# A change to a kernel

A Trainium2 kernel in raw Bass. Each change is traced through the code before it is run; then its result is given, and at the end why.

## The inputs

From the reference program:

~~~python
D_MODEL = 1024
BATCH = 1
SEQ = 256
DEPTH = 2
GRID_W = 64
CTX_LEN = 256
N_HEADS = 8
N_KV_HEADS = 2
HEAD_DIM = 64
GROUP = N_HEADS // N_KV_HEADS
ATTN_W = N_HEADS * HEAD_DIM
KV_W = N_KV_HEADS * HEAD_DIM
CONV_W = D_MODEL // 2
CONV_K = 3
WINDOW = 128
BLOCK = 128
D_FF = 2816
ROPE_THETA = 10000.0
EPS = 1e-6
N_MOD = 9
NEG_INF = -1e30
PROJ_SIZES = (ATTN_W, KV_W, KV_W, CONV_W, CONV_W, CONV_W, D_MODEL, D_MODEL)
PROJ_W = ATTN_W + 2 * KV_W + 3 * CONV_W + 2 * D_MODEL
kernel_name = 'hybrid_dit_gqa_sink_shortconv_macaron'
_drawn_inputs = setup_inputs
def setup_inputs(seed: int = 0) -> dict:
    key = jax.random.key(seed)
    ks = jax.random.split(key, 20)
    def nrm(k, shape, scale):
        return jax.random.normal(k, shape, jnp.float32) * scale
    return {
        'x': nrm(ks[0], (BATCH, SEQ, D_MODEL), 1.0),
        'c': nrm(ks[1], (BATCH, D_MODEL), 1.0),
        'ctx': nrm(ks[2], (BATCH, CTX_LEN, D_MODEL), 1.0),
        'c_ctx': nrm(ks[3], (D_MODEL,), 1.0),
        'w_ada': nrm(ks[4], (DEPTH, D_MODEL, N_MOD * D_MODEL), 0.5 * D_MODEL ** -0.5),
        'b_ada': nrm(ks[5], (DEPTH, N_MOD * D_MODEL), 0.02),
        'norm_w': 1.0 + nrm(ks[6], (DEPTH, 3, D_MODEL), 0.02),
        'ffn1_wi': nrm(ks[7], (DEPTH, D_MODEL, 2 * D_FF), D_MODEL ** -0.5),
        'ffn1_wo': nrm(ks[8], (DEPTH, D_FF, D_MODEL), D_FF ** -0.5),
        'w_in': nrm(ks[9], (DEPTH, D_MODEL, PROJ_W), D_MODEL ** -0.5),
        'conv_w': nrm(ks[10], (DEPTH, CONV_K, CONV_W), CONV_K ** -0.5),
        'sink': nrm(ks[11], (DEPTH, N_HEADS), 0.5),
        'w_oa': nrm(ks[12], (DEPTH, ATTN_W, D_MODEL), ATTN_W ** -0.5),
        'w_ob': nrm(ks[13], (DEPTH, CONV_W, D_MODEL), CONV_W ** -0.5),
        'w_out': nrm(ks[14], (DEPTH, D_MODEL, D_MODEL), D_MODEL ** -0.5),
        'ffn2_wi': nrm(ks[15], (DEPTH, D_MODEL, 2 * D_FF), D_MODEL ** -0.5),
        'ffn2_wo': nrm(ks[16], (DEPTH, D_FF, D_MODEL), D_FF ** -0.5),
        'final_norm_w': 1.0 + nrm(ks[17], (D_MODEL,), 0.02),
    }
def setup_inputs(seed=0):
    import zlib
    import numpy as np
    out = dict(_drawn_inputs(seed))
    spreads = {}
    factors = {'ctx': 3.357, 'norm_w': 4.582, 'sink': 8.0, 'final_norm_w': 2.88}
    for name, (base, spread) in spreads.items():
        noise = np.random.default_rng([zlib.crc32(name.encode()), seed]).standard_normal(out[name].shape)
        drawn = base * np.exp(spread * noise) if base else spread * noise
        out[name] = __import__('jax').numpy.asarray(drawn.astype(out[name].dtype))
    for name, factor in factors.items():
        out[name] = (out[name] * factor).astype(out[name].dtype)
    return out
~~~

## The kernel

This version passes the check below. Parts that the changes do not touch are left out, as marked.

~~~python
from contextlib import ExitStack
import numpy as np
import concourse.bass as bass
from concourse import mybir
P = 128
F32 = mybir.dt.float32
F32R = mybir.dt.float32r
ALU = mybir.AluOpType
ACT = mybir.ActivationFunctionType
AX_X = mybir.AxisListType.X
D = 1024
DC = D // P
SEQ = 256
CTX = 256
TOK = SEQ + CTX
DEPTH = 2
NMOD = 9
HEADS, KV_HEADS, HD = 8, 2, 64
ATTN_W, KV_W, CONV_W = HEADS * HD, KV_HEADS * HD, D // 2
# ... lines 20 to 24 left out
FC = DFF // P
GROUPS = FC // 2
EPS = 1e-6
SCALE = HD ** -0.5
# ... lines 29 to 36 left out
RING = 4
PIECE = 8 * P
V_NORM, V_CONV, V_FIN, V_C = 0, 48, 72, 80
V_BADA = 96
NVEC = V_BADA + DEPTH * NMOD * DC
def shape_constants():
    d = np.arange(P) % HD
    t = np.arange(SEQ)
    pos = np.where((d < HD // 2)[:, None], (t // GRID_W)[None, :], (t % GRID_W)[None, :]).astype(np.float32)
    inv = (np.float32(10000.0) ** (-(d % (HD // 4)).astype(np.float32) / np.float32(HD // 4))).astype(np.float32)
    ang = (pos * inv[:, None]).astype(np.float32)
    rot = np.zeros((P, P))
    for i in range(P):
        if i % (HD // 2) < HD // 4:
            rot[i + HD // 4, i] = -1.0
        else:
            rot[i - HD // 4, i] = 1.0
# ... lines 54 to 58 left out
SHORT_AT = 112
LEAD = 16
def span(t):
    at = SHORT_AT if t == SEQ else 0
    return slice(at, at + t)
# ... lines 64 to 66 left out
ACT_UNITS = [u for u, k in enumerate(UNITS) if k[0] in "qkcg"]
DVE_UNITS = [u for u, k in enumerate(UNITS) if k[0] in "ub"]
def piece_plan():
    first, n, ways = {}, 0, []
    for l in range(DEPTH):
        for name, count in (("wi1", WI_P), ("wo1", WO_P), ("proj", PROJ_P), ("oa", OA_P), ("ob", OB_P),
                            ("out", OUT_P), ("wi2", WI_P), ("wo2", WO_P)):
            first[name, l] = n
            ways += [4 if name == "proj" and j in (1, 3, 4, 5) else 2 if name == "oa" else 1 for j in range(count)]
            n += count
    at, loaded = [0] * RING, []
    for j, w in enumerate(ways):
        at[j % RING] += 16 * w
        loaded.append(at[j % RING])
    return first, loaded, n
FIRST, LOADED, PIECES = piece_plan()
ADA_BATCHES = ((0, "wi", 2, 4), (0, "wo", 6, 2), (1, "wi", 8, 4), (1, "wo", 12, 2), (2, "wi", 14, 4))
def ada_batch(f, which):
    return next((b for b, (g, w, _, _) in enumerate(ADA_BATCHES) if (g, w) == (f, which)), None)
# ... lines 86 to 88 left out
def ada_ready(u):
    if u < 2:
        return QUARTERS
    return QUARTERS + 2 * (1 + next(b for b, (_, _, first, count) in enumerate(ADA_BATCHES) if first <= u < first + count))
# ... lines 93 to 96 left out
def build(nc, x, c, ctx, c_ctx, w_ada, b_ada, norm_w, ffn1_wi, ffn1_wo, w_in, conv_w, sink, w_oa, w_ob, w_out,
          ffn2_wi, ffn2_wo, final_norm_w, consts, out):
    stack = ExitStack()
    with stack:
        def sb(name, shape, dt=F32):
            return stack.enter_context(nc.sbuf_tensor(name, shape, dt))
        def sem(name):
            return stack.enter_context(nc.semaphore(name))
        X = sb("X", [P, DC, TOK])
        with ExitStack() as r:
            r.enter_context(nc.sbuf_tensor("h_lead", [P, LEAD], F32))
            hH = r.enter_context(nc.sbuf_tensor("hH", [P, DC, TOK], F32R))
            hL = r.enter_context(nc.sbuf_tensor("hL", [P, DC, TOK], F32R))
        with ExitStack() as r:
            nearH = r.enter_context(nc.sbuf_tensor("nearH", [P, DC, TOK], F32R))
            nearL = r.enter_context(nc.sbuf_tensor("nearL", [P, DC, TOK], F32R))
        sb("ada_lead", [P, LEAD])
# ... lines 114 to 118 left out
        T = sb("T", [P, 4, TOK])
        cst = sb("cst", [P, N_CONST])
        VT = sb("VT", [P, NVEC])
        mod = sb("mod", [P, DEPTH * NMOD, DC, 2])
        normA = sb("normA", [P, DC, 2])
        gateH = sb("gateH", [P, DC, 2])
        cact = sb("cact", [P, 2, DC])
        sinkP = sb("sinkP", [P, DEPTH * HEADS])
        sinkN = sb("sinkN", [P, DEPTH * HEADS])
        epsT = sb("epsT", [P, 1])
        root = sb("root", [P, 2, 2, 4])
        stat = sb("stat", [P, 6, 4])
        sel = sb("sel", [P, P // 4])
        sb("to_row", [P, 79])
        with ExitStack() as r:
            acc = r.enter_context(nc.sbuf_tensor("acc", [P, 2, D], F32))
            with ExitStack() as s:
                GH = s.enter_context(nc.sbuf_tensor("GH", [P, FC, TOK], F32R))
                GL = s.enter_context(nc.sbuf_tensor("GL", [P, FC, TOK], F32R))
            with ExitStack() as s:
                acc2 = s.enter_context(nc.sbuf_tensor("acc2", [P, 2, D], F32))
                late_sums = s.enter_context(nc.sbuf_tensor("late_sums", [P, 2, 2, D // 32], F32))
            with ExitStack() as s:
                s.enter_context(nc.sbuf_tensor("products_front", [P, FC - 6, TOK], F32))
                adaA = s.enter_context(nc.sbuf_tensor("adaA", [P, D], F32))
                rowS = s.enter_context(nc.sbuf_tensor("rowS", [P, TOK], F32))
                adaB = s.enter_context(nc.sbuf_tensor("adaB", [P, D], F32))
                s.enter_context(nc.sbuf_tensor("products_mid", [P, 1 + FC - 4, TOK], F32))
                adaC = s.enter_context(nc.sbuf_tensor("adaC", [P, 2, D], F32))
            with ExitStack() as s:
                s.enter_context(nc.sbuf_tensor("before_squares", [P, 36, TOK], F32))
                sqT = s.enter_context(nc.sbuf_tensor("sqT", [P, 4, TOK], F32))
# ... lines 151 to 160 stand in the diff
                YL = mb("YL", [P, CC, TOK], F32R)
                GA = mb("GA", [P, DC, TOK])
                PT = mb("PT", [P, 4, TOK])
                with ExitStack() as s2:
                    GB = s2.enter_context(nc.sbuf_tensor("GB", [P, DC, TOK], F32))
                cC = mb("cC", [P, 2, TOK])
                cU = mb("cU", [P, 2, 2, SEQ + 2])
                cY = mb("cY", [P, 2, TOK])
                ropeT = mb("ropeT", [P, 2, SEQ])
            with ExitStack() as s:
                xin = s.enter_context(nc.sbuf_tensor("xin", [P, 4, D], F32))
                vin = s.enter_context(nc.sbuf_tensor("vin", [P, 3, P], F32))
                ada0a = s.enter_context(nc.sbuf_tensor("ada0a", [P, 4, D], F32))
                s.enter_context(nc.sbuf_tensor("around_rows", [P, 9, P], F32))
                ada0b = s.enter_context(nc.sbuf_tensor("ada0b", [P, 8, D], F32))
# ... lines 176 to 181 stand in the diff
        ps += [scored[:, 0], scored[:, 1], turned[:, 0], turned[:, 1]]
        cosT, sinT = cst[:, 0:SEQ], cst[:, SEQ:2 * SEQ]
        o = 2 * SEQ
        ada0 = [ada0a[:, k] for k in range(4)] + [ada0b[:, k] for k in range(8)] + [xin[:, k] for k in range(4)]
        ada_wi = [adaA[:], adaB[:], adaC[:, 0], adaC[:, 1]]
        ada_wo = [adaW[:, k] for k in range(4)]
        rotM, ident, meanM, mask0, mask1 = (cst[:, o + j * P:o + (j + 1) * P] for j in range(5))
        loaded = [sem(f"loaded{i}") for i in range(RING)]
        hi_done = sem("hi_done")
# ... lines 191 to 224 left out
        rope_mm, rope_done, q_hi, q_lo = sem("rope_mm"), sem("rope_done"), sem("q_hi"), sem("q_lo")
# ... lines 226 to 229 left out
        pv_mm, o_hi, o_lo = sem("pv_mm"), sem("o_hi"), sem("o_lo")
# ... lines 231 to 237 left out
        T_NORM = [TOK, TOK, TOK, TOK, TOK, SEQ, SEQ]
# ... lines 239 to 244 left out
        def norm_half(v, hf):
            return sum(halves(T_NORM[q]) for q in range(v)) + hf
        def h_order(v):
            if not beneath(v):
                return [(m, hf) for m in range(DC) for hf in range(halves(T_NORM[v]))]
            return [(m, hf) for hf in range(2) for m in range(4)] + [(m, hf) for m in range(4, DC) for hf in range(2)]
        def h_count(v, m, hf=None):
            hf = halves(T_NORM[v]) - 1 if hf is None else hf
# ... lines 253 to 258 stand in the diff
            return slice(hf * SEQ, (hf + 1) * SEQ)
        def h_span(v, hf):
            at = hf * SEQ + (SHORT_AT if T_NORM[v] == SEQ else 0)
            return slice(at, at + SEQ)
        def tiles(l):
            return 3 if l == 0 else 2
        def step_count(l, i):
            return (0 if l == 0 else PAIRS * tiles(0)) + i + 1
        def due(l, h, after):
# ... lines 268 to 272 left out
        def out_span(l, j):
            return slice(SEQ, TOK) if j == 2 else span(TOK if l == 0 else SEQ) if l else slice(0, SEQ)
        def chunk_halves(l, name):
            return 2 if name == "wo1" or (l == 0 and name in ("out", "wo2")) else 1
        def wait_chunk(eng, l, name, m, hf=0):
            names = ("wo1", "oa", "ob", "out", "wo2")
# ... lines 279 to 282 left out
            else:
                pieces = {"wo1": WO_P, "oa": OA_P, "ob": OB_P, "out": OUT_P, "wo2": WO_P}[name]
                eng.wait_ge(w_used, FIRST[name, l] + pieces)
        squares = [T[:, m] for m in range(4)] + [sqT[:, m] for m in range(4)]
        first_squares = (T, sqT)
# ... lines 288 to 304 left out
        block = stack.enter_context(nc.Block())
        @block.sync
        def _(sp):
# ... lines 308 to 310 left out
            def first_ada(q):
                for kk, dst in enumerate((ada0a[:], ada0b[:, 0:4]) if q < 2 else (ada0b[:, 4:8], xin[:])):
                    for j in range(2):
                        at, col = j * TOK + q % 2 * SEQ, j * D + q * SEQ
                        sp.dma_start(dst[:, :, at:at + SEQ],
# ... lines 316 to 333 left out
            def ffn_loads(l, name, wi, wo):
                n0 = FIRST["wi" + name, l]
# ... lines 336 to 352 left out
                n0 = FIRST["wo" + name, l]
# ... lines 354 to 358 left out
            for l in range(DEPTH):
                ffn_loads(l, "1", ffn1_wi[l], ffn1_wo[l])
                n0 = FIRST["proj", l]
                wv = w_in[l].rearrange("(k p) n -> p k n", p=P)
                for j in range(18):
# ... lines 364 to 366 left out
                    if kind[0] == "q":
                        n = n0 + j
                        slot_free(n, 0)
                        dst = raw[:, n % RING, :].rearrange("p (k b r d) -> p k b r d", k=4, b=2, r=2)
                        for b in range(2):
                            for r in range(2):
                                col = Q0 + (2 * i + b + 4 * r) * HD
                                sp.dma_start(dst[:, :, b, r, :], wv[:, 4 * kh:4 * kh + 4, col:col + HD]
# ... lines 375 to 381 left out
                for b in range(4):
                    n = FIRST["oa", l] + b
                    slot_free(n, 0)
                    for r in range(2):
                        sp.dma_start(raw[r * HD:(r + 1) * HD, n % RING, :],
                                     w_oa[l, (b + 4 * r) * HD:(b + 4 * r + 1) * HD, :]).then_inc(loaded[n % RING], 16)
                for k in range(4):
                    load_rows(FIRST["ob", l], k, w_ob[l], k)
                for k in range(DC):
                    load_rows(FIRST["out", l], k, w_out[l], k)
# ... lines 392 to 400 left out
        def _(pool):
            def load_ada(b):
# ... lines 403 to 406 left out
                elif which == "wi":
                    pool.wait_ge(w_used, FIRST["wi" + name, f // 2])
                else:
                    pool.wait_ge(w_used, FIRST["wo" + name, f // 2])
# ... lines 411 to 418 left out
            def add_squares(v):
                for hf in range(halves(T_NORM[v])):
                    q = norm_half(v, hf)
                    for i, (m, k) in enumerate(((0, 1), (2, 3), (0, 2)) + (((0, 4),) if beneath(v) else ())):
# ... lines 423 to 431 left out
            for b in range(4):
                pool.wait_ge(sq_done, 2 * b + 2)
                nc.gpsimd.tensor_tensor(T[:, b, 0:SEQ], T[:, b, 0:SEQ], T[:, b, SEQ:TOK], ALU.add).then_inc(sq_four, 1)
# ... lines 435 to 445 left out
        def _(pe):
            mm = nc.tensor.matmul
            def triple(dst, wa, wb, ra, rb, start, stop, group_check=True):
                kw = {} if group_check else {"skip_group_check": True}
                mm(dst, wa, ra, start=start, stop=False, **kw)
                mm(dst, wa, rb, start=False, stop=False, **kw)
                return mm(dst, wb, ra, start=False, stop=stop, **kw)
            def ada_sums(q):
                wait(pe, row_out, q)
                for k in range(DC):
                    if k % 4 == 0:
                        pe.wait_ge(ada0_loaded[2 * q + k // 4], 32)
                    for h in range(2):
                        g = 2 * (k % 2) + h
                        at = h * TOK + q % 2 * SEQ
                        last = mm(ps[5][32 * g:32 * g + 2, 0:SEQ], cact[:, :, k], ada0[8 * (q // 2) + k][:, at:at + SEQ],
                                  start=(k < 2), stop=(k >= DC - 2), skip_group_check=True)
# ... lines 463 to 483 left out
            def opening(n0, v, ts, mids={}, between=None, ahead={}):
# ... lines 485 to 488 left out
                def chunk(js, kk, cols, rows, mid=None, first=None):
                    for j in js:
# ... lines 491 to 493 left out
                        for b in range(2):
                            w = weights(j, kk % 4, b)
                            mm(ps[banks(j) + b][:, cols], wH[:, s, w], h_of(v)[0][:, kk, rows], start=(kk == 0 and cols.start == 0), stop=False,
                               skip_group_check=True)
                            mm(ps[banks(j) + b][:, cols], wL[:, s, w], h_of(v)[0][:, kk, rows], start=False, stop=False,
                               skip_group_check=True)
# ... lines 500 to 510 left out
                if v == 0:
                    for js, kks in (([0, 1], range(4)), ([2, 3], (4, 5)), ([2], (6, 7)), ([3], (6, 7))):
                        for kk in kks:
# ... lines 514 to 516 left out
                            last = chunk(js, kk, slice(0, TOK), slice(0, TOK), first=mids.get(kk))
# ... lines 518 to 530 left out
                for kk in (4, 6):
                    for j in (2, 3):
                        t = ts[j - 2]
                        pe.wait_ge(lo_done, n0 + j + 1)
                        for k in (kk, kk + 1):
                            pe.wait_ge(h_hi, h_count(v, k))
                            last = chunk([j], k, slice(0, t), span(t) if nh == 1 else slice(0, t))
                        if kk == 6:
                            last.then_inc(w_used, 1)
            def columns_piece(n0, j, banks, kh, t, i=0, cs=None, rows=(hH, hL)):
                cs = slice(0, t) if cs is None else cs
                s = (n0 + j) % RING
                pe.wait_ge(lo_done, i * 4 + (n0 + j + 1))
                for k in range(4):
                    kk = 4 * kh + k
                    ws = [slice(k * 2 * P + b * P, k * 2 * P + (b + 1) * P) for b in range(2)]
                    for b, w in enumerate(ws):
                        last = triple(ps[banks + b][:, 0:t], wH[:, s, w], wL[:, s, w], rows[0][:, kk, cs], rows[1][:, kk, cs],
                                      kk == 0, kk == DC - 1, False)
                last.then_inc(w_used, 1)
            def rows_piece(n0, j, k, ra, rb, t, start, stop, i=0, bank_wait=None):
                s = (n0 + j) % RING
                pe.wait_ge(lo_done, i * 4 + (n0 + j + 1))
                for m in range(DC):
                    if bank_wait is not None:
                        bank_wait(m)
                    last = triple(ps[bank_of(m)][:, 0:t], wH[:, s, m * P:(m + 1) * P], wL[:, s, m * P:(m + 1) * P],
                                  ra[:, bass.ds(k, 1), span(t)].rearrange("p a t -> p (a t)") if not isinstance(k, int) else ra[:, k, span(t)],
                                  rb[:, bass.ds(k, 1), span(t)].rearrange("p a t -> p (a t)") if not isinstance(k, int) else rb[:, k, span(t)],
                                  start, stop, False)
                    if stop and m < DC - 1:
                        last.then_inc(acc_mm, 1)
                last.then_inc(w_used, 1)
            def last_rows(n0, k, ra, rb, t, v):
                pe.wait_ge(lo_done, n0 + k + 2)
                nh = halves(t)
                for hf in range(nh):
                    rows = span(t) if nh == 1 else side(hf)
                    for at, m in enumerate(TURN):
                        if hf == 1:
                            pe.wait_ge(x_ready, x_count(v, at, 0))
                        for kk in (k, k + 1):
                            s = (n0 + kk) % RING
                            ws = slice(m * P, (m + 1) * P)
                            last = triple(ps[bank_of(m)][:, side(hf)], wH[:, s, ws], wL[:, s, ws], ra[:, kk, rows],
                                          rb[:, kk, rows], False, kk == k + 1, False)
                        if at < DC - 1 or hf < nh - 1:
                            last.then_inc(acc_mm, 1)
                        if hf == 1 and at == 2:
                            mean_squares(v, 0)
                        if hf == 1 and at == 5:
# ... lines 582 to 598 left out
            def single_sum(v, m):
# ... lines 600 to 607 left out
                for tb in range(2):
                    last = mm(ps[4][:, 2 * tb:2 * tb + 2], squares[m][:, tb * P:(tb + 1) * P], meanM[:, 0:2],
                              start=(m == 0 and tb == 0), stop=(m == 7), skip_group_check=True)
# ... lines 611 to 623 left out
            def keep_busy(n):
                for _ in range(n):
                    mm(ps[0][:, 0:P], ident, cst[:, 0:P], start=True, stop=True, skip_group_check=True)
            def mean_squares(v, hf):
                q = norm_half(v, hf)
                wait(pe, x_ready, x_count(v, DC - 1 if hf else 0, halves(T_NORM[v]) - 1))
                for m in sum_tiles(v):
# ... lines 631 to 634 left out
                    for tb in range(2):
                        cs = slice(hf * SEQ + tb * P, hf * SEQ + (tb + 1) * P)
                        last = mm(ps[norm_bank(hf)][:, 2 * tb:2 * tb + 2], squares[m][:, cs], meanM[:, 0:2],
                                  start=(m == 0 and tb == 0), stop=(m == 6), skip_group_check=True)
                last.then_inc(mean_mm, 1)
            def mean_first(hf, b):
# ... lines 641 to 644 left out
                for tb in range(2):
                    at = 4 * hf + 2 * tb
                    last = mm(ps[4][:, at:at + 2], first_squares[hf][:, b, tb * P:(tb + 1) * P], meanM[:, 0:2],
                              start=(hf == 0 and b == 0 and tb == 0), stop=(b == 3), skip_group_check=True)
                if (hf, b) == (1, 3):
                    last.then_inc(mean_mm, 2)
            def stir(n, bank=7):
                for _ in range(n):
                    mm(ps[bank][:, 0:P], blank, blank, start=True, stop=True, skip_group_check=True)
            def spread_roots(v, hf):
                pe.wait_ge(rms_diag, norm_half(v, hf) + 1 if v > 0 else 2)
                mm(ps[norm_bank(hf)][:, 0:SEQ], meanM, T[:, 2, side(hf)], start=True, stop=True, skip_group_check=True
# ... lines 657 to 659 left out
            def ffn(f, v):
                l, name = f // 2, "12"[f % 2]
                t = T_NORM[v]
                n0 = FIRST["wi" + name, l]
# ... lines 664 to 688 left out
                n0 = FIRST["wo" + name, l]
                if b is not None:
                    pe.wait_ge(ada_out, QUARTERS + 2 * (b + 1))
                def bank_wait(m):
# ... lines 693 to 697 left out
                for j in range(RING):
                    rows_piece(n0, j, j, GH, GL, t, j == 0, False, bank_wait=bank_wait if j == 0 else None)
                with pe.Fori(1, FC // RING) as i:
                    for j in range(RING):
                        rows_piece(n0, j, i * RING + j, GH, GL, t, False, False, i)
                pe.wait_ge(g_lo, 2 * GROUPS * (f + 1))
                last_rows(n0, FC - 2, GH, GL, t, v + 1)
            def rope(l, bi):
                pe.wait_ge(in_c, 48)
                o = (bi + 1) % 5
                pe.wait_ge(proj_act, 26 * l + (1 if bi == 4 else 3 + bi))
                if o >= 2:
                    pe.wait_ge(rope_done, 5 * l + o - 1)
                mm(ps[4 + o % 2][:, 0:SEQ], rotM, T[:, min(bi, 3), 0:SEQ], start=True, stop=True).then_inc(rope_mm, 1)
# ... lines 712 to 717 left out
                        pe.wait_ge(proj_dve, 8 * l + 2 * DVE_UNITS.index(p) + 2)
            def scores(l, i):
                b, j = divmod(i, tiles(l))
                if i == 0:
                    pe.wait_ge(q_lo, 5 * (l + 1))
                    pe.wait_ge(v_turned, l + 1)
                else:
                    pe.wait_ge(p_exp, step_count(l, i - 1))
                keys = slice(0, TOK) if j < 2 else slice(SEQ, TOK)
# ... lines 727 to 737 stand in the diff
                pe.wait_ge(p_norm, step_count(l, i))
                if i > 0:
                    pe.wait_ge(pt_act, step_count(l, i - 1))
                    pe.wait_ge(pt_dve, step_count(l, i - 1))
                    wait(pe, o_lo, weighed_after(l, i - 1))
                for r in range(2):
                    for q in range(4):
                        at = q * P if j < 2 else (q % 2) * CTX + (q // 2) * P
                        last = nc.tensor.transpose(turned[:, r, q * P:(q + 1) * P],
                                                   T[:, 2 * (i % 2) + r, at:at + P], ident)
                last.then_inc(pt_mm, 1)
            def weigh_values(l, i):
# ... lines 750 to 753 left out
                for kb in range(nk):
                    for r in range(2):
                        rows = slice(r * HD, (r + 1) * HD)
                        if j == 2:
                            src, dst = PT[:, 2 * r, kb * CTX:(kb + 1) * CTX], turned[rows, 0, 0:SEQ]
                        else:
                            src = PT[:, 2 * r:2 * r + 2, kb * P:(kb + 1) * P]
                            dst = turned[rows, 0, 0:SEQ].rearrange("p (t q) -> p t q", t=2)
                        last = mm(dst, VT32[:, (2 if j == 2 else 0) + kb, rows], src, start=(kb == 0),
                                  stop=(kb == nk - 1), skip_group_check=True)
                last.then_inc(pv_mm, 1)
            def mixers(l):
                v = 3 * l + 1
                t = TOK if l == 0 else SEQ
                n0 = FIRST["proj", l]
                opening(n0, v, (TOK, t), second_norm(v),
                        (lambda: ada_late(v)) if v == 1 else None)
                for h in range(4, PROJ_P):
# ... lines 772 to 790 left out
                    i = due(l, h, 0)
                    if i is not None:
                        scores(l, i)
                    if kh == 0:
                        unit_banks_free(l, u)
                    columns_piece(n0 + h, 0, 2 * (u % 2), kh, t, rows=h_of(3 * l + 1))
                def oa_bank(m):
                    if m == 0:
                        pe.wait_ge(o_lo, 8 if l == 0 else 12)
# ... lines 800 to 806 stand in the diff
                for k in range(4):
                    rows_piece(FIRST["ob", l] + k, 0, k, YH, YL, t, k == 0, k == 3, bank_wait=ob_bank if k == 0 else None)
                def out_bank(m):
                    pe.wait_ge(ob_out, 8 * l + m + 1)
                for k in range(DC - 2):
                    pe.wait_ge(m_lo, 8 * l + k + 1)
                    rows_piece(FIRST["out", l] + k, 0, k, hH, hL, t, k == 0, False,
                               bank_wait=out_bank if k == 0 else None)
                pe.wait_ge(m_lo, 8 * (l + 1))
                last_rows(FIRST["out", l], DC - 2, hH, hL, t, v + 1)
# ... lines 817 to 819 left out
            for hf, came in enumerate((in_x, in_ctx)):
# ... lines 821 to 852 left out
        def _(act):
            av = nc.scalar.activation
            def hi(n0, j=0, i=0):
# ... lines 856 to 864 left out
                av(wH[:, s, :], raw[:, s, :], ACT.Copy).then_inc(hi_done, 1)
            def square(v, i, hf):
                act.wait_ge(x_ready, x_count(v, i, hf))
                av(squares[i][:, side(hf)], X[:, chunk_at(v, i), side(hf)], ACT.Square).then_inc(sq_done, 1)
            def square_root(v, hf):
                act.wait_ge(mean_mm, norm_half(v, hf) + 1)
                av(root[:, hf, 0], ps[norm_bank(hf)][:, 0:4], ACT.Sqrt, bias=epsT[:, 0:1]).then_inc(rms, 1)
            def shift(v, m, hf):
                act.wait_ge(hp_done, h_count(v, m, hf))
                av(h_of(v)[0][:, m, h_span(v, hf)], T[:, m % 2, side(hf)], ACT.Identity,
                   bias=mod[:, 9 * (v // 3) + 3 * (v % 3), m, hf:hf + 1]).then_inc(h_hi, 1)
            def norm_act(v, n0):
                nh = halves(T_NORM[v])
                if v > 0:
                    if nh == 1:
                        av(stat[:, 0, 0:1], epsT[:], ACT.Sqrt)
                    for m in range(DC):
                        square(v, m, 0)
                        if v == 6 and m in FIN_ACT:
                            av(weighed[:, m, :], X[:, chunk_at(v, m), 0:SEQ], ACT.Copy,
# ... lines 885 to 887 left out
                elif v == 6:
                    square_root(v, 0)
                    for half in (1, 0):
                        act.wait_ge(fin_root, 1)
                        act.wait_ge(fin_T, DC if half == 0 else 4)
                        av(yout[:, 0, half * TOK:(half + 1) * TOK], ps[half][:], ACT.Copy, scale=root[:, 0, 1, 0:1]
# ... lines 894 to 896 left out
                elif v == 0:
                    act.wait_ge(vec_step, 1)
                    av(stat[:, 0, 0:1], epsT[:], ACT.Silu)
                    for hf in range(2):
                        for b in range(4):
                            act.wait_ge(x_ready, 4 * hf + b + 1)
                            av(first_squares[hf][:, b, :].rearrange("p (m t) -> p m t", m=2), X[:, 2 * b:2 * b + 2, side(hf)],
                               ACT.Square).then_inc(sq_done, 2)
                    act.wait_ge(vec_out, 1)
                    av(cact[:].rearrange("p v k -> p (v k)"), VT[:, V_C:V_C + 16], ACT.Silu).then_inc(c_silu, 1)
                    av(stat[:, 0, 1:2], epsT[:], ACT.Sqrt)
                    act.wait_ge(mean_mm, 2)
                    av(root[:, :, 0], ps[4][:, 0:8].rearrange("p (h q) -> p h q", h=2), ACT.Sqrt, bias=epsT[:, 0:1]
# ... lines 910 to 942 left out
            def silu_evac(f, t, i):
                static = isinstance(i, int)
                for b in range(2):
                    act.wait_ge(w_used, i * RING + (FIRST["wi" + "12"[f % 2], f // 2] + 4))
                    wait(act, g_lo, i * 2 + 2 * GROUPS * f)
                    av(T[:, 2 + b, 0:t], ps[2 + b][:, 0:t], ACT.Silu).then_inc(g_silu, 1)
                for b in range(2):
                    act.wait_ge(g_prod, i * 2 + (2 * GROUPS * f + b + 1))
                    if static:
                        dst = GH[:, 2 * i + b, span(t)]
                    else:
                        dst = GH[:, bass.ds(i * 2 + b, 1), span(t)].rearrange("p a t -> p (a t)")
                    av(dst, T[:, 2 + b, 0:t], ACT.Copy).then_inc(g_hi, 1)
            def ffn_act(f, v):
                l, name = f // 2, "12"[f % 2]
                t = T_NORM[v]
                n0 = FIRST["wi" + name, l]
                n0w = n0
                def value_evac(i):
                    for b in range(2):
                        act.wait_ge(w_used, i * RING + (n0w + 3))
                        av(T[:, b, 0:t], ps[b][:, 0:t], ACT.Copy).then_inc(a_out, 1)
# ... lines 965 to 985 left out
                n0 = FIRST["wo" + name, l]
# ... lines 987 to 991 left out
            def mixers_act(l):
                t = TOK if l == 0 else SEQ
                n0 = FIRST["proj", l]
                a0 = 26 * l
                def probs(i):
# ... lines 997 to 999 left out
                    for r in range(2):
                        for q in range(nq):
                            cs = slice(0, TOK) if j < 2 else slice(q * CTX, (q + 1) * CTX)
                            c = r * nq + q
                            av(T[:, 2 * (i % 2) + r, cs], scored[:, r, cs], ACT.Exp, bias=stat[:, 1, c:c + 1], scale=SCALE,
                               accum_out=stat[:, 2, c:c + 1])
                    for r in range(2):
                        h = HEADS * l + b + 4 * r
                        last = av(stat[:, 3, r * nq:(r + 1) * nq], stat[:, 1, r * nq:(r + 1) * nq], ACT.Exp,
                                  bias=sinkP[:, h:h + 1])
                    last.then_inc(p_exp, 1)
                def turned_probs(i):
                    act.wait_ge(pt_mm, step_count(l, i))
                    av(PT[:, i % tiles(l) % 2, :], turned[:, 0, :], ACT.Copy).then_inc(pt_act, 1)
# ... lines 1014 to 1020 stand in the diff
                    banks = [ps[2 * (u % 2) + b] for b in range(2)]
                    if kind == "kv":
                        av(T[:, 3, :], banks[0][:], ACT.Copy).then_inc(proj_act, 1)
                        av(V32[:], banks[1][:], ACT.Copy).then_inc(proj_act, 1)
                    elif kind[0] == "q":
                        for b in range(2):
                            bi = 2 * int(kind[1]) + b
                            if bi == 3:
                                act.wait_ge(q_lo, 5 * l + 1)
                            av(T[:, bi, 0:t], banks[b][:, 0:t], ACT.Copy).then_inc(proj_act, 1)
                    elif kind[0] == "c":
                        if kind == "c1":
                            act.wait_ge(y_lo, 4 * l + 2)
                        for b in range(2):
                            av(cC[:, b, 0:t], banks[b][:, 0:t], ACT.Copy).then_inc(proj_act, 1)
                    else:
# ... lines 1037 to 1040 left out
                        for b in range(2):
                            av(G[:, 2 * (i % 4) + b, 0:t], banks[b][:, 0:t], ACT.Tanh, scale=0.5
                               ).then_inc(proj_act, 1)
                def conv_high(pair):
                    for b in range(2):
                        act.wait_ge(proj_dve, 8 * l + 2 * DVE_UNITS.index(5 + 3 * pair) + b + 1)
                        av(YH[:, 2 * pair + b, span(t)], cY[:, b, 0:t], ACT.Copy).then_inc(y_hi, 1)
# ... lines 1048 to 1050 left out
                for h in range(3, PROJ_P + 1):
# ... lines 1052 to 1054 left out
                        hi(n0 + h + 3)
                    i = due(l, h, 3)
                    if i is not None and i % tiles(l) > 0:
                        head_out(i)
                    i = due(l, h, 2)
                    if i is not None:
                        turned_probs(i)
                    i = due(l, h, 0)
                    if i is not None:
# ... lines 1064 to 1077 stand in the diff
                        unit_evac(h // 2 - 1)
                for n in range(FIRST["oa", l] + 3, FIRST["out", l] + 2):
                    hi(n)
                for m in range(DC):
                    act.wait_ge(ob_sum, 8 * l + m + 1)
                    av(hH[:, m, span(t)], GB[:, m, 0:t], ACT.Copy).then_inc(m_hi, 1)
                    if m in (0, 3):
                        hi(FIRST["out", l] + 2 + m // 3)
                for n in range(FIRST["out", l] + 4, FIRST["out", l] + DC + 2):
# ... lines 1087 to 1095 left out
            norm_act(0, FIRST["wi1", 0])
            for l in range(DEPTH):
                ffn_act(2 * l, 3 * l)
                norm_act(3 * l + 1, FIRST["proj", l])
                mixers_act(l)
                norm_act(3 * l + 2, FIRST["wi2", l])
                ffn_act(2 * l + 1, 3 * l + 2)
                norm_act(3 * l + 3, FIRST["wi1", 1] if l == 0 else None)
        @block.vector
        def _(dve):
            tt, ts, stt = nc.vector.tensor_tensor, nc.vector.tensor_scalar, nc.vector.scalar_tensor_tensor
# ... lines 1107 to 1112 left out
            def lo(n0, j=0, i=0):
# ... lines 1114 to 1117 left out
                tt(wL[:, s, :], raw[:, s, :], wH[:, s, :].bitcast(F32), ALU.subtract).then_inc(lo_done, 1)
# ... lines 1119 to 1122 left out
            def ada_evac(q):
                dve.wait_ge(ada_T, q + 1)
                dst = mod[:, 0:2, 2 * q:2 * q + 2]
# ... lines 1126 to 1128 left out
                tt(dst, part[:, :, :, 0, 0:2], bias, ALU.add).then_inc(ada_part, 1)
                dve.wait_ge(ada_part, q + 1)
                tt(dst, part[:, :, :, 1, 0:2], dst, ALU.add).then_inc(ada_out, 1)
            def batch_evac(b):
# ... lines 1133 to 1135 left out
                at = V_BADA + DC * first
                bias = VT[:, at:at + DC * count].rearrange("p (u k) -> p u k", u=count)
                for v in range(2):
                    tt(mod[:, first:first + count, :, v], part[:, v], bias, ALU.add).then_inc(ada_out, 1)
            def ada_tile(dst, src, n, folded):
# ... lines 1141 to 1144 left out
                for v in range(2):
                    if k == 0:
                        ts(dst[:, v, :], src, cact[:, v, k:k + 1], None, ALU.mult).then_inc(acc_step, 1)
                    else:
                        dve.wait_ge(acc_step, 2 * n - 1 + v)
                        stt(dst[:, v, :], src, cact[:, v, k:k + 1], dst[:, v, :], ALU.mult, ALU.add).then_inc(acc_step, 1)
            def fold(src, dst, n):
                dve.wait_ge(acc_step, 2 * DC * (n + 1))
                nc.vector.tensor_reduce(dst, src[:].rearrange("p v (c i) -> p (v c) i", i=32), AX_X, ALU.add,
                                        apply_transpose=True).then_inc(ada_folded, 1)
            def inverse_root(v, hf):
# ... lines 1156 to 1158 left out
                for tb in range(2):
                    cs = slice(hf * SEQ + tb * P, hf * SEQ + (tb + 1) * P)
                    ins = ts(T[:, 2, cs], ident, root[:, hf, 1, 2 * tb:2 * tb + 1], float(D), ALU.mult, ALU.mult)
                ins.then_inc(rms_diag, 1)
            def add_pair(v, m, hf):
                q = norm_half(v, hf)
                dve.wait_ge(sq_done, DC * q + m + 2)
                tt(squares[m][:, side(hf)], squares[m][:, side(hf)], squares[m + 1][:, side(hf)], ALU.add
                   ).then_inc(sq_pair, 1)
            def scaled(v, m, hf):
# ... lines 1169 to 1172 left out
                stt(T[:, m % 2, side(hf)], X[:, m, side(hf)], normA[:, m, hf:hf + 1],
                    ps[norm_bank(hf)][:, 0:SEQ], ALU.mult, ALU.mult).then_inc(hp_done, 1)
            def low(v, m, hf):
                dve.wait_ge(h_hi, h_count(v, m, hf))
                stt(h_of(v)[1][:, m, h_span(v, hf)], T[:, m % 2, side(hf)], mod[:, 9 * (v // 3) + 3 * (v % 3), m, hf:hf + 1],
                    h_of(v)[0][:, m, h_span(v, hf)].bitcast(F32), ALU.add, ALU.subtract).then_inc(h_lo, 1)
# ... lines 1179 to 1190 left out
            def norm_dve(v, n0):
# ... lines 1192 to 1203 left out
                else:
                    for b in range(4):
                        dve.wait_ge(sq_done, 2 * b + 10)
                        tt(sqT[:, b, 0:SEQ], sqT[:, b, 0:SEQ], sqT[:, b, SEQ:TOK], ALU.add).then_inc(sq_pair, 1)
# ... lines 1208 to 1223 left out
                elif v == 0:
# ... lines 1225 to 1227 left out
                    for tb in range(4):
                        ins = ts(T[:, 2, tb * P:(tb + 1) * P], ident, root[:, tb // 2, 1, 2 * (tb % 2):2 * (tb % 2) + 1],
# ... lines 1230 to 1232 left out
                    for q in range(QUARTERS):
# ... lines 1234 to 1239 left out
                        scale_vector(0, q + 1, slice(2 * q, 2 * q + 2))
# ... lines 1241 to 1278 left out
                for at, (m, hf) in enumerate(order):
                    if at + 1 < len(order):
                        scaled(v, *order[at + 1])
# ... lines 1282 to 1288 left out
            def scale_vector(v, need=None, ks=slice(0, DC)):
# ... lines 1290 to 1301 left out
            def product(f, t, i):
                for b in range(2):
                    dve.wait_ge(g_silu, i * 2 + (2 * GROUPS * f + b + 1))
                    dve.wait_ge(a_out, i * 2 + (2 * GROUPS * f + b + 1))
                    tt(T[:, 2 + b, 0:t], T[:, 2 + b, 0:t], T[:, b, 0:t], ALU.mult).then_inc(g_prod, 1)
                for b in range(2):
# ... lines 1308 to 1313 left out
                    tt(low, T[:, 2 + b, 0:t], high.bitcast(F32), ALU.subtract).then_inc(g_lo, 1)
            def ffn_dve(f, v):
                l, name = f // 2, "12"[f % 2]
                t = T_NORM[v]
                n0 = FIRST["wi" + name, l]
# ... lines 1319 to 1355 left out
                n0 = FIRST["wo" + name, l]
# ... lines 1357 to 1371 left out
            def rope_dve(l, bis):
                t = TOK if l == 0 else SEQ
                for bi in bis:
                    o = (bi + 1) % 5
                    dve.wait_ge(rope_mm, 5 * l + o + 1)
                    w = T[:, min(bi, 3), 0:SEQ]
                    mark(tt(ropeT[:, bi % 2, :], ps[4 + o % 2][:, 0:SEQ], sinT, ALU.mult))
                    mark(tt(w, w, cosT, ALU.mult))
                    settle()
# ... lines 1381 to 1390 stand in the diff
                    for b in range(2):
                        tap = VT[:, V_CONV + (l * CONV_K + k) * CC + 2 * pair + b:][:, 0:1]
                        src = cU[:, b, 0:segs, k:k + SEQ]
                        dst = cY[:, b, 0:segs * SEQ].rearrange("p (s t) -> p s t", s=segs)
                        if k == 0:
                            mark(ts(dst, src, tap, None, ALU.mult))
                        else:
                            mark(stt(dst, src, tap, dst, ALU.mult, ALU.add))
                    settle()
            def y_low(l, pair, t):
                for b in range(2):
                    dve.wait_ge(y_hi, 4 * l + 2 * pair + b + 1)
                    tt(YL[:, 2 * pair + b, span(t)], cY[:, b, 0:t], YH[:, 2 * pair + b, span(t)].bitcast(F32),
                       ALU.subtract).then_inc(y_lo, 1)
            def mixers_dve(l):
                t = TOK if l == 0 else SEQ
                segs = t // SEQ
                n0 = FIRST["proj", l]
# ... lines 1409 to 1414 left out
                def unit_evac(u):
# ... lines 1416 to 1418 left out
                    if kind[0] == "u":
                        dve.wait_ge(proj_act, 26 * l + 2 * ACT_UNITS.index(u - 1) + 2)
                        for b in range(2):
                            tt(cU[:, b, 0:segs, 1:SEQ + 1], banks[b][:, 0:t].rearrange("p (s t) -> p s t", s=segs),
                               cC[:, b, 0:t].rearrange("p (s t) -> p s t", s=segs), ALU.mult).then_inc(proj_dve, 1)
                    else:
                        for b in range(2):
                            w = cY[:, b, 0:t]
                            tt(w, banks[b][:, 0:t], w, ALU.mult).then_inc(proj_dve, 1)
                def per_head(columns, b):
                    return columns[:].rearrange("p (l r b) -> p l b r", l=DEPTH, r=2)[:, l, b]
                def maxima(i):
                    b, j = divmod(i, tiles(l))
                    dve.wait_ge(s_mm, step_count(l, i))
                    if j < 2:
                        edge, cs = ((mask0, slice(P, 2 * P)), (mask1, slice(0, P)))[j]
                        mark(tt(scored[:, :, cs], scored[:, :, cs], edge.unsqueeze(1).broadcast_to([P, 2, P]), ALU.add))
                        settle()
                        mark(nc.vector.tensor_reduce(stat[:, 0, 0:2], scored[:], AX_X, ALU.max))
# ... lines 1438 to 1440 left out
                    else:
                        mark(nc.vector.tensor_reduce(stat[:, 0, 0:4].rearrange("p (r q) -> p r q", r=2),
                                                     scored[:].rearrange("p r (q k) -> p r q k", q=2), AX_X, ALU.max))
# ... lines 1444 to 1447 left out
                def normalise(i):
                    nq = 2 if i % tiles(l) == 2 else 1
                    dve.wait_ge(p_exp, step_count(l, i))
                    mark(tt(stat[:, 4, 0:2 * nq], stat[:, 2, 0:2 * nq], stat[:, 3, 0:2 * nq], ALU.add))
# ... lines 1452 to 1454 left out
                    for r in range(2):
                        for q in range(nq):
                            cs = slice(0, TOK) if nq == 1 else slice(q * CTX, (q + 1) * CTX)
                            c = r * nq + q
                            ins = ts(T[:, 2 * (i % 2) + r, cs], T[:, 2 * (i % 2) + r, cs], stat[:, 5, c:c + 1], None, ALU.mult)
                    ins.then_inc(p_norm, 1)
                def turned_probs(i):
                    dve.wait_ge(pt_mm, step_count(l, i))
                    nc.vector.tensor_copy(PT[:, 2 + i % tiles(l) % 2, :], turned[:, 1, :]).then_inc(pt_dve, 1)
                def head_out(i):
# ... lines 1465 to 1471 stand in the diff
                    if h == 4:
                        rope_dve(l, (4,))
                    if h in (5, 7):
                        rope_dve(l, (h - 5, h - 4))
                    i = due(l, h, 1)
                    if i is not None:
                        normalise(i)
                    i = due(l, h, 3)
                    if i is not None and i % tiles(l) > 0:
# ... lines 1481 to 1496 left out
                for n in range(FIRST["oa", l] + 3, FIRST["oa", l] + 6):
                    lo(n)
                for m in range(DC):
                    wait_chunk(dve, l, "oa", m)
                    stt(GA[:, m, 0:t], GA[:, m, 0:t], 1.0, ps[bank_of(m)][:, 0:t], ALU.add, ALU.mult
                        ).then_inc(oa_out, 1)
                for n in range(FIRST["ob", l] + 2, FIRST["ob", l] + 6):
# ... lines 1504 to 1509 left out
                def branch_sum(m):
                    dve.wait_ge(ob_out, 8 * l + m + 1)
                    tt(GB[:, m, 0:t], GB[:, m, 0:t], GA[:, m, 0:t], ALU.add).then_inc(ob_sum, 1)
                def branch_low(m):
                    dve.wait_ge(m_hi, 8 * l + m + 1)
                    tt(hL[:, m, span(t)], GB[:, m, 0:t], hH[:, m, span(t)].bitcast(F32),
                       ALU.subtract).then_inc(m_lo, 1)
# ... lines 1517 to 1523 left out
                lo(FIRST["out", l] + 2)
                branch_sum(1)
                for m in range(1, DC):
# ... lines 1527 to 1529 left out
                    if m == 3:
                        lo(FIRST["out", l] + 3)
                for n in range(FIRST["out", l] + 4, FIRST["out", l] + DC + (2 if l == 0 else 1)):
# ... lines 1533 to 1543 left out
            norm_dve(0, FIRST["wi1", 0])
            for l in range(DEPTH):
                ffn_dve(2 * l, 3 * l)
                norm_dve(3 * l + 1, FIRST["proj", l])
                mixers_dve(l)
                norm_dve(3 * l + 2, FIRST["wi2", l])
                ffn_dve(2 * l + 1, 3 * l + 2)
                if l == 0:
                    norm_dve(3, FIRST["wi1", 1])
# ... lines 1553 to 1569 left out
~~~

## The check

Each version is built for the chip and then run in the instruction-level simulator with its race detector on. The run must end, and the outputs must be finite and agree with the reference within bounds. A version can fail by a data race, a semaphore race, a deadlock, NaN or inf, wrong values, a read of memory that it has not written, or a refusal by the build. The simulator fills memory that was never written with NaN and refuses most reads of bytes that still belong to an earlier tile.

## Change 1, to the kernel above

~~~diff
--- before.py
+++ after.py
@@ -151,10 +151,8 @@
             with ExitStack() as s:
                 def mb(name, shape, dt=F32):
                     return s.enter_context(nc.sbuf_tensor(name, shape, dt))
-                QH = mb("QH", [P, 4, TOK], F32R)
-                QL = mb("QL", [P, 4, TOK], F32R)
-                KH = mb("KH", [P, TOK], F32R)
-                KL = mb("KL", [P, TOK], F32R)
+                QS = mb("QS", [P, HEADS, TOK], F32R)
+                KA = mb("KA", [P, 2, TOK], F32R)
                 V32 = mb("V32", [P, TOK])
                 VT32 = mb("VT32", [P, 4, P])
                 YH = mb("YH", [P, CC, TOK], F32R)
@@ -176,6 +174,8 @@
             with ExitStack() as s:
                 yout = s.enter_context(nc.sbuf_tensor("yout", [P, 2, D], F32))
                 weighed = s.enter_context(nc.sbuf_tensor("weighed", [P, DC, SEQ], F32))
+        by_pair = QS[:].rearrange("p (b r) t -> p b r t", r=2)
+        OH, OL = by_pair[:, :, 0], by_pair[:, :, 1]
         ps = [stack.enter_context(nc.psum_tensor(f"ps{i}", [P, TOK], F32)) for i in range(4)]
         scored = stack.enter_context(nc.psum_tensor("scored", [P, 2, TOK], F32))
         turned = stack.enter_context(nc.psum_tensor("turned", [P, 2, TOK], F32))
@@ -253,6 +253,14 @@
             return DC * norm_half(v, 0) + h_order(v).index((m, hf)) + 1
         def h_of(v):
             return (nearH, nearL) if v == 4 else (hH, hL)
+        def twice(l, r):
+            if r == 0:
+                return KA
+            if l == 1:
+                return hH[:, 0:2]
+            return nearH[:].rearrange("p k t -> p (k t)")[:, LEAD:LEAD + 2 * TOK].rearrange("p (k t) -> p k t", k=2)
+        def own(r):
+            return slice(r * HD, (r + 1) * HD)
         def norm_bank(hf):
             return 7 if hf else 4
         def side(hf):
@@ -727,11 +735,10 @@
                 for q in range(2 if j == 2 else 1):
                     qs = slice((j + q) * P, (j + q + 1) * P)
                     dst = slice(0, TOK) if j < 2 else slice(q * CTX, (q + 1) * CTX)
-                    for n, (a, c) in enumerate(((QH, KH), (QL, KH), (QH, KL))):
+                    for n in range(2):
                         for r in range(2):
-                            rows = slice(r * HD, (r + 1) * HD)
-                            last = mm(scored[:, r, dst], a[rows, b, qs], c[rows, keys], start=(n == 0 and q == 0),
-                                      stop=(n == 2), skip_group_check=True)
+                            last = mm(scored[:, r, dst], QS[:, 2 * b + r, qs], twice(l, r)[:, n, keys],
+                                      start=(n == 0 and q == 0), stop=(n == 1), skip_group_check=True)
                 last.then_inc(s_mm, 1)
             def transpose_probs(l, i):
                 j = i % tiles(l)
@@ -800,7 +807,7 @@
                     if m == 4:
                         pe.wait_ge(proj_act, 26 * (l + 1))
                 for k in range(4):
-                    rows_piece(FIRST["oa", l] + k, 0, k, QH, QL, t, k == 0, k == 3, bank_wait=oa_bank if k == 0 else None)
+                    rows_piece(FIRST["oa", l] + k, 0, k, OH, OL, t, k == 0, k == 3, bank_wait=oa_bank if k == 0 else None)
                 def ob_bank(m):
                     pe.wait_ge(oa_out, 8 * l + m + 1)
                 pe.wait_ge(y_lo, 4 * (l + 1))
@@ -1014,7 +1021,7 @@
                 def head_out(i):
                     b, j = divmod(i, tiles(l))
                     act.wait_ge(pv_mm, weighed_after(l, i))
-                    av(QH[:, b, out_span(l, j)], turned[:, 0, 0:SEQ], ACT.Copy).then_inc(o_hi, 1)
+                    av(OH[:, b, out_span(l, j)], turned[:, 0, 0:SEQ], ACT.Copy).then_inc(o_hi, 1)
                 def unit_evac(u):
                     kind = UNITS[u]
                     act.wait_ge(w_used, n0 + (3 if u == 0 else 2 * u + 2))
@@ -1064,14 +1071,19 @@
                         probs(i)
                     if h == 4:
                         act.wait_ge(rope_done, 5 * l + 1)
-                        av(KH[:], T[:, 3, :], ACT.Copy).then_inc(q_hi, 1)
+                        for r in range(2):
+                            for side_of in (r, 1 - r):
+                                last = av(twice(l, r)[own(side_of), 0], T[own(r), 3, :], ACT.Copy)
+                        last.then_inc(q_hi, 1)
                     if h == 5:
                         act.wait_ge(v_T, l + 1)
                         av(VT32[:].rearrange("p b d -> p (b d)"), ps[6][:], ACT.Copy).then_inc(v_turned, 1)
                     if h in (5, 7):
                         for bi in (h - 5, h - 4):
                             act.wait_ge(rope_done, 5 * l + bi + 2)
-                            av(QH[:, bi, 0:t], T[:, bi, 0:t], ACT.Copy).then_inc(q_hi, 1)
+                            for r in range(2):
+                                last = av(QS[own(r), 2 * bi + r, 0:t], T[own(r), bi, 0:t], ACT.Copy)
+                            last.then_inc(q_hi, 1)
                     if h in (13, 19):
                         conv_high((h - 13) // 6)
                     if h % 2 == 0 and h >= 8 and h // 2 - 1 in ACT_UNITS:
@@ -1381,10 +1393,15 @@
                     tt(w, w, ropeT[:, bi % 2, :], ALU.add).then_inc(rope_done, 1)
                 for bi in bis:
                     dve.wait_ge(q_hi, 5 * l + (bi + 1) % 5 + 1)
-                    if bi < 4:
-                        tt(QL[:, bi, 0:t], T[:, bi, 0:t], QH[:, bi, 0:t].bitcast(F32), ALU.subtract).then_inc(q_lo, 1)
-                    else:
-                        tt(KL[:], T[:, 3, :], KH[:].bitcast(F32), ALU.subtract).then_inc(q_lo, 1)
+                    for r in range(2):
+                        if bi < 4:
+                            last = tt(QS[own(1 - r), 2 * bi + r, 0:t], T[own(r), bi, 0:t],
+                                      QS[own(r), 2 * bi + r, 0:t].bitcast(F32), ALU.subtract)
+                        else:
+                            for side_of in (r, 1 - r):
+                                last = tt(twice(l, r)[own(side_of), 1], T[own(r), 3, :],
+                                          twice(l, r)[own(r), 0].bitcast(F32), ALU.subtract)
+                    last.then_inc(q_lo, 1)
             def conv_taps(l, pair):
                 segs = 2 if l == 0 else 1
                 for k in range(CONV_K):
@@ -1465,7 +1482,7 @@
                     b, j = divmod(i, tiles(l))
                     dve.wait_ge(o_hi, weighed_after(l, i))
                     at = out_span(l, j)
-                    tt(QL[:, b, at], turned[:, 0, 0:SEQ], QH[:, b, at].bitcast(F32), ALU.subtract).then_inc(o_lo, 1)
+                    tt(OL[:, b, at], turned[:, 0, 0:SEQ], OH[:, b, at].bitcast(F32), ALU.subtract).then_inc(o_lo, 1)
                 lo(n0 + 4)
                 lo(n0 + 5)
                 for h in range(3, PROJ_P):
~~~

### Trace

1. Hunks in order.
 - Allocation: `QH`, `QL` (8 KiB each per partition) become `QS` [P,8,512], 16 KiB. `KH`, `KL` (2 KiB each) become `KA` [P,2,512], 4 KiB.
 - Views: `OH`, `OL` are the even and odd rows of `QS`.
 - Helpers: `twice(l, r)` names `KA`, `hH[:, 0:2]`, or a flat window of `nearH`; `own(r)` names a partition half.
 - `scores`: three 64-row products become two 128-row products into `scored`.
 - `oa` rows and ACT `head_out`: `QH`/`QL` become `OH`/`OL`.
 - ACT at `h == 4`: four K copies, one `q_hi`. At `h in (5, 7)`: two Q copies for each `bi`, one `q_hi`.
 - DVE `rope_dve`: low parts into `QS` and `twice(...)[..., 1]`, one `q_lo` for each `bi`.
 - DVE `head_out`: `OL`, `OH`.

2. Allocation. 8+8+2+2 = 20 KiB before and 16+4 = 20 KiB after, so `V32` and everything behind it keep their addresses. Nothing in this hunk grows.

3. `OH`, `OL`. `QS[:].rearrange("p (b r) t -> p b r t", r=2)` then `[:, :, 0]` gives [P,4,512] with a row step of 1024 elements. Partitions stay in dim 0. `ra[:, k, span(t)]` with k = 0..3 reads `QS[:, 2k]`, so the operand is legal. The views close here.

4. Algebra of `scores`. For r = 0, `QS[0:64, 2b]` holds Q high and `QS[64:128, 2b]` holds Q low, the latter by `QS[own(1 - r), 2 * bi + r, ...]`. `twice[:, 0]` should hold K high in both halves and `twice[:, 1]` K low in both. Then n = 0 gives QhKh + QlKh, and n = 1 gives QhKl + QlKl. The extra QlKl term belongs to the exact product. `start` falls on n = 0, q = 0, and `stop` on n = 1. The arithmetic is sound if the operands hold those bytes.

5. Cross-half writes. For r = 0, ACT reads `T[0:64, 3]` and writes partitions 64..127. For the DVE low part, both SBUF inputs start in `own(r)`, so in the same quadrant, and only the output changes half. This avoids the Trainium skill's Vector hang condition, which needs two SBUF inputs starting in different quadrants.

6. Which bytes does `twice(l, 1)` name? The printed allocation order is: `X`; then a block holding `h_lead` (16 floats), `hH`, `hL`; that block exits and frees them; then a second block holding `nearH`, `nearL`, which also exits; then `sb("ada_lead", ...)`. Let B be the address after `X`.
 - `h_lead` is at B and `hH` at B + 64 bytes.
 - `nearH` is at B, since the first block had already been released.
 - `ada_lead` is at B too.
 
 The same exit-and-reuse construction lays `GH`, `acc2`, `adaA` and the mixer buffers over one another.

7. Could `hH` nevertheless be storage separate from `nearH`? A size estimate opposes it. `X` is 16 KiB, the h pair 32 KiB, `raw`/`wH`/`wL` 48 KiB if each has four slots of 1024 floats, `T` 8 KiB, `acc` 8 KiB, and `GH`+`GL` 2·22·2 = 88 KiB. That is 200 KiB before the constants and small tiles, which add about 7 to 8 KiB. The Trainium skill's SBUF page gives about 208 KiB usable, so a second 32 KiB pair would not fit. The declarations of the weight buffers are left out, but the reuse already follows from the printed exits.

8. The l = 0 window: `nearH` flattened, elements `LEAD:LEAD + 2 * TOK` = 16..1039. In bytes that is B+64 .. B+4159. `hH[:, 0:2]` covers B+64 and the next 2·512·4 = 4096 bytes, also B+64 .. B+4159. The two names denote exactly the same 4096 bytes. Is `hH` dead in the layer-0 mixers?

9. Liveness at l = 0. `mixers(0)` has v = 1, and `h_of(1)` returns `(hH, hL)`. `opening` handles pieces 0..3. The loop `for h in range(4, PROJ_P)` then calls `columns_piece(n0 + h, 0, 2 * (u % 2), kh, t, rows=h_of(3 * l + 1))`, with kk = 4·kh + k. Each kh = 0 piece reads `hH` rows 0, 1, 2, 3. With two pieces to a unit these are h = 4, 6, 8 and so on, to the last unit. Rows 0 and 1 are therefore needed through nearly the whole projection.

10. The writer. ACT at `h == 4` waits `rope_done >= 1` and issues `av(twice(l, r)[own(side_of), 0], T[own(r), 3, :], ACT.Copy)`. With r = 1 this overwrites `hH` row 0 on all 128 partitions. DVE then waits `q_hi >= 1` and overwrites row 1 with K low. `rope_done` = 1 follows the K rotation's `rope_mm` = 1. None of the increments named says that later kh = 0 pieces have finished reading.

11. Can some wait still order ACT against PE? `columns_piece` waits only `lo_done` for its own weights. For piece 6, ACT's loop at h = 3 shows `hi(n0 + h + 3)`, which is n0 + 6, issued before the `h == 4` copies. That split therefore does not carry the K copy into PE's wait. If the K rotation comes before piece 4 on PE, piece 4 is exposed as well. The exact PE position of `rope` is left out, as is the DVE position of the matching `lo`. The K copies still carry no read-release from the remaining kh = 0 pieces. The engines are independent processors, so ACT's write and PE's read of the same `hH` bytes can overlap. Later pieces that a longer chain orders after the write would multiply the weights by K data instead of normalised activations.

12. l = 1. `h_of(4)` is `(nearH, nearL)`, and `twice(1, 1)` is `hH[:, 0:2]`, at B+64 .. B+4159. `nearH` rows 0 and 1 occupy B .. B+4095, and row 2 begins at B+4096. The K copy lands on rows 0, 1 and the first 16 elements of row 2, all in rows that the kh = 0 pieces still read. Swapping the names between layers separates nothing.

13. Remaining places. `q_hi` and `q_lo` still rise once for each `bi`, five per layer, attached to the last instruction of each group. The groups run in order on one queue, and ACT and DVE are described as strict FIFO, so the counts keep their meaning. `QS[:, 4]` now overlaps `late_sums`, which formerly lay under `QL`. ACT reaches it at bi = 2 behind `rope_done >= 4`, after the `ada_late` call that `opening` carries. The lines of `ada_late` are left out, and no fault is shown there. `head_out` writes columns 0..255 or 256..511 of pair b's own rows, as before.

14. Weighing. The packed Q layout, the two-product sum and the counts hold. The second K copy sits on projection input still being read, in both layers. The first meeting is in layer 0, between ACT's copy at `h == 4` and PE's kh = 0 pieces. Wrong scores and projections would follow, but the unordered access comes first. The forecast is a data race on the `hH` bytes.

Verdict before the run: it fails with a data race (chance of passing: 9 in 100).

### Result

The version failed with a data race.

~~~text
RaceCondition: Single-core race (core 0)
WRITE(nearH) without proper synchronization with prior op READ(hH) which is PE instruction #1943, but this WRITE is only synchronized with PE instructions through #1937.
Prior Instruction I-3050 :  PE Matmult out=[dt.float32@ps1_set:[[512, 128], [1, 512]]] in=[dt.float32r@hH_set:[[4096, 128], [1, 512]], dt.float32r@wL_set+2176:[[4096, 128], [1, 128]]] start_tensor_calc=False stop_tensor_calc=False tile_size=(128, 128) tile_position=(0, 0) 
Current Instruction I-10338 : ACT Activation out=[dt.float32r@nearH_set+262160:[[4096, 64], [1, 512]]] in=[dt.float32@T_set+132608:[[2048, 64], [1, 512]], 0, 1, 0] func=ActivationFunctionType.Copy 
~~~

## Trying a fix

Steps 8 to 10 found it: ACT's K copy `I-10338` writes `nearH` row 0 from element 16, the `hH` bytes PE #1943 reads, ordered only through #1937. A repair needs separate 4 KiB storage in both layers. The tail behind `GB` supplies it; waiting would stall the interleaved scores.

~~~diff
--- before.py
+++ after.py
@@ -162,4 +162,5 @@
                 with ExitStack() as s2:
                     GB = s2.enter_context(nc.sbuf_tensor("GB", [P, DC, TOK], F32))
+                    KB = s2.enter_context(nc.sbuf_tensor("KB", [P, 2, TOK], F32R))
                 cC = mb("cC", [P, 2, TOK])
                 cU = mb("cU", [P, 2, 2, SEQ + 2])
@@ -255,9 +256,5 @@
             return (nearH, nearL) if v == 4 else (hH, hL)
         def twice(l, r):
-            if r == 0:
-                return KA
-            if l == 1:
-                return hH[:, 0:2]
-            return nearH[:].rearrange("p k t -> p (k t)")[:, LEAD:LEAD + 2 * TOK].rearrange("p (k t) -> p k t", k=2)
+            return KB if r else KA
         def own(r):
             return slice(r * HD, (r + 1) * HD)
~~~

`KB` occupies 80 to 84 KiB of the mixer region, beyond `GB` and `ropeT` and inside the 88 KiB of `GH` and `GL`. Its bytes otherwise hold `GL` rows 18 and 19 and `adaC[:, 0]`. Their uses lie in the feed-forward phases, ordered by `rope_done` before and `w_used` after. The new risk is an unseen use of `adaC`, or a hidden fault in the untested score operands. Both seem small, so a pass is expected. Chance of passing: 87 in 100.

The patched version passed the check.

The run confirms that separate storage for the second K copy closes the race in both layers; the patched version was not run on a chip. It cures the fault and keeps the whole change, at a cost of 4 KiB behind `GB` that lie within the span of `GH` and `GL`. "Stall" is too weak: if, as is likely, the first scores precede the last kh = 0 piece, a wait for that piece would deadlock. The try's claim that `rope_done` and `w_used` order every use of the bytes under `KB` rests partly on left-out lines; the pass bears it out. No other place needs mending.

## Why change 1 failed

The rule comes from the code's own layout: buffers laid over one another share bytes, so the earlier contents need their last read finished, and a wait that follows it, before a new write by another engine. The old `KH` and `KL` lay in the mixer region, apart from the projection input, and needed no wait for its reads. `rope_done` counts rotations, not those reads. A chip would be harmed: its engines run independently, and later pieces would multiply by K data.

The trace in hindsight. Steps 8 to 10 decided it: identical bytes, live rows, no read-release. The result settles step 7's doubt, since the message pairs a `nearH` write with an `hH` read, and step 11's: a piece after the covered PE point is exposed.

One side remark is false. Step 13 says "columns 0..255 or 256..511"; in layer 1 `out_span` gives `span(SEQ)`, columns 112..367. Its "as before" still holds.

Step 7's weight-buffer sizes and step 11's piece 6 wait rested on left-out lines. The message's `ps1` means an even unit, so piece 6 is not the reported one. The failing run stopped before step 12's layer 1 overlap; the patched version removes that one too.

To carry over. When a change parks new data in a buffer under another name, work out the byte overlap of the two names and list every later read of the older one, then look for a wait that follows the last of them.
